# A change to a kernel

A Trainium2 kernel in Tile. Each change is traced through the code before it is run; then its result is given, and at the end why.

## The inputs

From the reference program:

~~~python
D_MODEL = 1024
BATCH = 1
SEQ = 512
DEPTH = 1
DEC_BATCH = 8
DEC_SEQ = 1
PAST_LEN = 1024
PAGE_SIZE = 128
HEAD_DIM = 64
NSA_HEADS = 8
NSA_KV = 2
NSA_REP = NSA_HEADS // NSA_KV
NSA_WIDTH = NSA_HEADS * HEAD_DIM
NSA_KV_WIDTH = NSA_KV * HEAD_DIM
CMP_LEN = 32
CMP_STRIDE = 16
SLC_BLOCK = 64
SLC_TOPK = 16
WINDOW = 512
MOBA_HEADS = 8
MOBA_WIDTH = MOBA_HEADS * HEAD_DIM
MOBA_BLOCK = 256
MOBA_TOPK = 3
N_BUCKETS = 32
MAX_EXACT = N_BUCKETS // 2
MAX_DISTANCE = 128
NSA_QBLOCK = 32
MOBA_QBLOCK = 16
LN_EPS = 1e-5
DEEPNORM_ALPHA = (2 * DEPTH) ** 0.25
DEEPNORM_BETA = (8 * DEPTH) ** -0.25
IN_WIDTHS = (NSA_WIDTH, NSA_KV_WIDTH, NSA_KV_WIDTH, NSA_KV_WIDTH, NSA_KV_WIDTH, NSA_KV_WIDTH, NSA_KV_WIDTH,
             3 * NSA_HEADS, NSA_WIDTH, MOBA_WIDTH, MOBA_WIDTH, MOBA_WIDTH, MOBA_WIDTH, D_MODEL, D_MODEL)
kernel_name = 'nsa_moba_gated_hybrid_step'
~~~

The reference program's inputs, by name, type and shape:

~~~text
x_prompt: float32 [1, 512, 1024]
x_sample: float32 [8, 1, 1024]
cache_nsa_cmp: float32 [80, 1, 128, 2, 2, 64]
cache_nsa_slc: float32 [80, 1, 128, 2, 2, 64]
cache_moba: float32 [80, 1, 128, 2, 8, 64]
state_nsa_win: float32 [1, 8, 512, 2, 2, 64]
page_table: int32 [8, 8]
c_prompt: float32 [1, 1024]
c_sample: float32 [8, 1024]
rel_bias: float32 [32, 16]
w_ada: float32 [1, 1024, 3072]
b_ada: float32 [1, 3072]
w_in: float32 [1, 1024, 5912]
phi_pos: float32 [1, 2, 32, 64]
phi_w1: float32 [1, 2, 2048, 64]
phi_b1: float32 [1, 2, 64]
phi_w2: float32 [1, 2, 64, 64]
phi_b2: float32 [1, 2, 64]
w_up_a: float32 [1, 512, 1024]
w_up_b: float32 [1, 512, 1024]
w_out: float32 [1, 1024, 1024]
ln_g: float32 [1, 1024]
ln_b: float32 [1, 1024]
~~~

## The kernel

This version passes the check below. Parts that the changes do not touch are left out, as marked.

~~~python
import math
from contextlib import ExitStack
import numpy as np
import concourse.bass as bass
from concourse import mybir
F32 = mybir.dt.float32
F32R = mybir.dt.float32r
I32 = mybir.dt.int32
AF = mybir.ActivationFunctionType
OP = mybir.AluOpType
AX = mybir.AxisListType.X
PSUM = bass.MemoryType.PSUM
DRAM = bass.MemoryType.DRAM
D = 1024
T = 512
NS = 8
NT = T + NS
HB = NT // 2
NPAGE = 64
NPHYS = 80
# ... lines 21 to 26 left out
COLS = (["kc", "vc", "ks", "kw", "vs", "vw"]
# ... lines 28 to 30 left out
FILLS = [["ks", "kw", "vs", "vw", "ag", "q0", "q1", "q2", "q3"],
         ["bq0", "bq1", "bq2"], ["bq3", "bv0"], ["bk0", "z0"], ["z1"], ["bv1", "bk1"], ["bv2", "bk2"], ["bv3", "bk3"],
         ["z2", "z3", "bz0", "m0"],
         ["bz1", "bz2", "bz3", "g0", "m1", "m2", "g1", "m3", "m4", "g2", "m5", "m6", "g3", "m7"]]
DEC_SHARE = [0.06, 0.12, 0.22, 0.34, 0.4, 0.45, 0.52, 0.57]
DEC, DEC_PACE = 50000.0, 0.7
PHIS = 32000.0
ATT = [20000] * 4 + [7500] * 4
SECOND = 3, 4, 6, 7
# ... lines 40 to 48 stand in the diff
D_ = 1024
SEQ = (COLS[:3]
       + [n for f in FILLS for i in f if i != "ks" for n in ([f"ma{i[1]}", f"mb{i[1]}"] if i[0] == "m" else
                                          [f"g{2 * int(i[1])}", f"g{2 * int(i[1]) + 1}"] if i[0] == "g" else [i])]
       + [n for c in range(8) for n in [f"up{c}"] + ([f"wo{c // 2 - 1}"] if c % 2 and c > 1 else [])]
       + ["wo3"])
KOUT = ["kc", "vc", "ks", "kw", "vs", "vw"] + [f"{n}{t}" for n in ("bk", "bv") for t in range(4)]
_C = {}
_n = 0
for _name, _w in (("ident", 128), ("seli", 10), ("rowmask", 1), ("ones", 1), ("p16", 1),
# ... lines 59 to 63 left out
NC0 = _C["gsum"][0]
NC2 = _C["maskn"][0]
# ... lines 66 to 83 left out
def _constants():
# ... lines 85 to 98 left out
    def put(name, a):
        lo, hi = _C[name]
# ... lines 101 to 128 left out
def f32(ap):
    return ap.bitcast(F32)
class Flow:
    def __init__(self, gen, total):
        self.gen, self.total, self.done, self.live = gen, total, 0.0, True
    def step(self):
# ... lines 135 to 140 left out
def merge(*flows):
    while True:
# ... lines 143 to 145 left out
        min(live, key=Flow.share).step()
def drain(g):
    for _ in g:
        pass
def build(tc, A, dbg=None):
# ... lines 151 to 157 stand in the diff
            eng = engs[0][turns[0] % len(engs[0])]
            turns[0] += 1
        (nc.gpsimd if eng == "p" else nc.vector).tensor_sub(out, x, f32(hi))
    def view(ap, off, dims):
        return bass.AP(tensor=ap.tensor, offset=ap.offset + off, ap=[ap.ap[0]] + dims)
    def dump(name, ap):
        if dbg is not None and name in dbg:
            nc.sync.dma_start(dbg[name], ap)
    with ExitStack() as es:
        def open_pool(stack, name, side="left"):
            return stack.enter_context(tc.tile_pool(name=name, bufs=1, side=side, reuse_waits="tile"))
# ... lines 169 to 172 left out
        ps = es.enter_context(tc.tile_pool(name="ps", bufs=1, space=PSUM))
        dram = es.enter_context(tc.tile_pool(name="dram", bufs=1, space=DRAM))
        def bank(tag, bufs):
            return ps.tile([128, 512], F32, name=tag, tag=tag, bufs=bufs)
        def p_d():
            return bank("d", 3)
        def p_s():
            return bank("s", 2)
        def p_pt():
            return bank("pt", 1)
        def p_o():
            return bank("o", 1)
        def p_e():
            return bank("e", 1)
        def row(tag, bufs=1):
            return kvp.tile([128, NT], F32, name=tag, tag=tag, bufs=bufs)
        def pair(tag, dtype):
            return kvp.tile([128, 2, NT], dtype, name=tag, tag=tag, bufs={"kd": 3, "v2": 2}[tag])
        class Feed:
# ... lines 192 to 203 left out
                    t = self.pool.tile([128, self.width], F32, name="raw", tag=self.tag + "r", bufs=self.nraw)
# ... lines 205 to 211 left out
            def split_to(self, u):
                while self.ns <= u and self.ns < len(self.units):
                    i, v = self.units[self.ns]
                    self.load_to(i)
                    if i in self.apart:
                        self.ns += 1
                        continue
                    src = v(self.raw[i])
                    n = int(np.prod(src.shape[1:]))
                    hl = self.pool.tile([128, 2, 512], F32R, name="hl", tag=self.tag + "hl", bufs=self.nhl)
                    h, l = hl[:, 0, :n], hl[:, 1, :n]
                    if len(src.shape) == 3:
                        h, l = (t.rearrange("p (a b) -> p a b", a=src.shape[1]) for t in (h, l))
                    nc.scalar.copy(h, src)
                    lo(l, src, h)
                    self.part[self.ns] = hl
                    self.ns += 1
# ... lines 229 to 252 left out
        W = Feed([w_item(n) for n in SEQ], rg, "w", 1024, NRAW, NHL)
        W.apart = {i for i, n in enumerate(SEQ) if n in ("kc", "vc", "ks") or n[0] == "g"}
# ... lines 255 to 258 left out
        cst0 = per.tile([128, NC0], F32, name="cst0")
        hTh = per.tile([128, 8, NT], F32R, name="hTh")
        hTl = per.tile([128, 8, NT], F32R, name="hTl")
        cs = per.tile([128, 8, 32], F32, name="cs")
        ptt = per.tile([1, NPAGE], I32, name="ptt")
        vidx = per.tile([128, NS], I32, name="vidx")
# ... lines 265 to 269 left out
        gd = per.tile([128, 3], F32, name="gd")
        ksn = per.tile([128, 2, NS], F32, name="ksn")
        ksm = per.tile([128, 4, NS], F32, name="ksm")
        szs = per.tile([128, 8, NS], F32, name="szs")
# ... lines 274 to 276 left out
        cstd = per.tile([128, NC2 - NC0], F32, name="cstd")
        zn = per.tile([128, NS, 32], F32, name="zn")
# ... lines 279 to 281 left out
        m_d = dram.tile([8, 128, 2, NT], F32, name="m_d")
        band_d = dram.tile([16, 128, 385], F32, name="band_d")
        y = yp.tile([128, 8, NT], F32, name="y", tag="y")
        def const(name, rows=128):
            a, b = _C[name]
            return cst0[:rows, a:b] if a < NC0 else cstd[:rows, a - NC0:b - NC0]
        ident, ones = const("ident"), const("ones")
        OWN = [slice(0, 64), slice(64, 128)]
        ph_es = es.enter_context(ExitStack())
        pp = open_pool(ph_es, "phi")
        st_es = es.enter_context(ExitStack())
        st = open_pool(st_es, "start", "right")
        y2 = y.rearrange("p a b -> p (a b)")
# ... lines 295 to 302 stand in the diff
        pos = pp.tile([128, 2, 8, 2], F32, name="pos")
        cc = pp.tile([128, 1], F32, name="cc")
        w2 = pp.tile([128, 192], F32, name="w2")
        w1h = pp.tile([128, 2, 8, 128], F32R, name="w1h")
        w1l = pp.tile([128, 2, 8, 128], F32R, name="w1l")
        w2h = pp.tile([128, 192], F32R, name="w2h")
        w2l = pp.tile([128, 192], F32R, name="w2l")
        xr = {}
        def load_x(j):
            if j < 8:
                if j < 4:
                    xr[j] = row(*(("ev", 2), ("z", 1), ("tmp", 1), ("ev", 2))[j])
                else:
                    xr[j] = st.tile([128, NT], F32, name="xr", bufs=4)
                nc.sync.dma_start(xr[j], A["xT"][j])
        def u_tile(dtype=F32R):
            return pp.tile([128, 2, 2048], dtype, name="u", tag="u", bufs=2)
        ss = {}
        def load_ada(j):
            if j >= 8 or j in ss:
                return
            if j % 2 == 0:
                ss["t"] = u_tile(F32)
            ss[j] = ss["t"][:, j % 2]
# ... lines 327 to 353 stand in the diff
                for k in range(4):
                    c = hf * 1024 + k * 256
                    mm(p[32 * k:32 * k + 32, :256], cs[:, hf * 4 + k], ss[j][:, c:c + 256], hf == 0, hf == 1)
            load_x(j + 3)
# ... lines 358 to 374 stand in the diff
            nc.gpsimd.memset(bc[:, :, 31:64], BIG)
            nc.gpsimd.memset(cv2, 0.0)
            nc.gpsimd.memset(zn, 0.0)
            p = p_e()
            mm(p[:16, :384], tabx[:, 0:16], e[:, E_BAND:E_CMP], True, True)
            bs = st.tile([16, 384], F32, name="bs")
            nc.vector.tensor_copy(bs, p[:16, :384])
            D["band"] = bs
            p = p_e()
            for m in range(15):
                mm(p[:, m * 8:m * 8 + 8], e[:, E_CMP + m * 128:E_CMP + m * 128 + 128], tabx[:, 0:8], True, True)
            nc.vector.tensor_copy(bc[:, :, 16:31], p[:, :120].rearrange("p (m h) -> p h m", h=8))
            p = p_e()
            mm(p[:, :194], tabx[:, 16:144], e[:, E_DEC:E_WIN], True, True)
            mm(p[:, 256:386], tabx[:, 144:272], e[:, E_DEC:E_DEC + 130], True, True)
            nc.vector.tensor_copy(bdn, p[:, :194])
            nc.vector.tensor_copy(bdm, p[:, 256:386])
        first, early_w = {}, {}
        def early_load(n):
            expect(n)
            raw = W.take(0)
            early_w[n] = []
            for hf in range(2):
                if n == "ks" and hf:
                    t = [kvp.tile([128, T], F32R, name="kl", tag="kl", bufs=3) for _ in range(2)]
                else:
                    t = pair("v2" if n == "kc" else "kd", F32R)
                    t = [t[:, x, :512] for x in range(2)]
# ... lines 403 to 435 stand in the diff
            per_u = 4 if M == 128 else 8
            for hf in range(8 // per_u):
                hl = W.use()
                for bk in range(2):
                    for kk in range(per_u):
                        k = hf * per_u + kk
                        for j, (x, hb) in enumerate(((0, hTh), (1, hTh), (0, hTl))):
# ... lines 443 to 447 left out
        HALF = [slice(0, HB), slice(HB, NT)]
        def evac(acc, name, tag=("ev", 2)):
            ev = row(*tag)
            for bk in range(2):
                nc.scalar.copy(ev[:, HALF[bk]], acc[bk][:, :HB])
# ... lines 453 to 455 left out
        def gen_k(name, keep, acc=None):
            ev = evac(acc or (yield from dense(name)), name)
            nc.gpsimd.tensor_copy(keep, ev[:, T:])
            kd = pair("kd", F32R)
            kl = kvp.tile([128, T], F32R, name="kl", tag="kl", bufs=3)
            for g in range(2):
                own, oth = OWN[g], OWN[1 - g]
                nc.scalar.copy(kd[own, g, :T], ev[own, :T])
                nc.vector.tensor_copy(kd[oth, g, :T], ev[own, :T])
                lo(kl[own], ev[own, :T], kd[own, g, :T], "p")
            K2[name] = kd, kl
        def gen_v(name, vi):
# ... lines 468 to 475 left out
            p = p_d()
            nc.tensor.transpose(p[:NS, :128], ev[:, T:], ident)
            nc.vector.tensor_copy(vnew[:, vi, :], p[:NS, :128])
# ... lines 479 to 482 left out
        def gen_gates():
            acc = yield from dense("ag", 24)
            tg = row("ev", 2)[:24]
            for bk in range(2):
                nc.scalar.activation(tg[:, HALF[bk]], acc[bk][:24, :HB], AF.Tanh, scale=0.5)
            p = p_d()
            for t in range(4):
                nc.tensor.transpose(p[:, t * 24:t * 24 + 24], tg[:, t * 128:t * 128 + 128], ident[:24, :24])
            nc.tensor.transpose(p[:NS, 96:120], tg[:, T:], ident[:24, :24])
            nc.vector.tensor_scalar(gp, p[:, :96].rearrange("p (t c) -> p t c", t=4), 0.5, 0.5, op0=OP.mult, op1=OP.add)
            gs = pp.tile([NS, 24], F32, name="gs")
            nc.vector.tensor_scalar(gs, p[:NS, 96:120], 0.5, 0.5, op0=OP.mult, op1=OP.add)
            for b in range(NS):
                r = b % 4 * 32 + b // 4 * 8
                nc.gpsimd.dma_start(gd[r:r + 8], gs[b:b + 1].rearrange("p (h c) -> p h c", c=3))
            for i in range(4):
                src = gp[:, i, :].rearrange("p (h c) -> p h c", c=3)[:, :, 0]
                if i == 0:
                    nc.vector.tensor_scalar(gc[:, 3, :], src, const("rowmask"), None, op0=OP.mult)
                else:
# ... lines 503 to 509 stand in the diff
            nc.gpsimd.tensor_copy(szs[:, idx, :], t[:, T:])
            nc.gpsimd.tensor_mul(y[:, idx, :T], y[:, idx, :T], t[:, :T])
        TM = {}
        TM_TAGS = ["kd"] * 3 + ["v2"] * 2 + ["m"] * 3
        MM_TAGS = ["m"] * 4 + ["kd"] * 3 + ["v2"]
        KEEP_TAGS = ["v2"] + ["m"] * 3
        def m_tile(dtype, tag):
            if tag != "m":
                return pair(tag, dtype)
            return D["fm"].tile([128, 2, NT], dtype, name="m", tag="m", bufs=7)
        def gen_m(c):
            if "fm" in D:
                t = TM[c] = m_tile(F32, TM_TAGS[c])
            for i, n in enumerate(("ma", "mb")):
                acc = yield from dense(f"{n}{c}")
                to = t[:, i] if "fm" in D else D["at"].tile([128, NT], F32, name="mg", bufs=2)
                for bk in range(2):
                    nc.scalar.activation(to[:, HALF[bk]], acc[bk][:, :HB], AF.Tanh, scale=0.5)
                if "fm" not in D:
                    nc.sync.dma_start(m_d[c][:, i], to)
                    D["put"] = c + 1
        def gen_gate(i):
            hf, kp = divmod(i, 2)
            if kp == 0:
                D["gate"] = p_s()
            p = D["gate"]
            raw = []
            for k in range(2):
                expect(f"g{2 * i + k}")
                raw.append(W.take())
# ... lines 540 to 542 left out
            if kp == 1:
                nc.scalar.copy(D["ga"][hf], p)
        def fill_cost(names):
            return max(1.0, sum(2 * DENSE if n[0] == "m" else 1000 if n[0] == "g" else 1700 if n == "ag" else 1 if n == "ks" else DENSE for n in names))
        def fills(names):
            for n in names:
                k = int(n[-1]) if n[-1].isdigit() else 0
                if n == "ks":
                    yield from gen_k(n, ksn[:, 0, :], first["ks"])
# ... lines 552 to 565 left out
                elif n[:2] == "bq":
                    yield from gen_q(n, 4 + k)
                elif n[:2] == "bz":
                    yield from gen_z(n, 4 + k)
                elif n[:2] == "bv":
                    yield from gen_v(n, 2 + k)
# ... lines 572 to 593 stand in the diff
                u = p_s()
                for l in range(8):
                    for j, (wa, x) in enumerate(((w1h, 0), (w1l, 0), (w1h, 1))):
                        r = rhs(kv, x, l)
                        o = u[:, :n + 2] if n == 64 else u[:, :n]
                        if len(r.shape) == 4:
# ... lines 600 to 602 left out
                us.append(u)
            if n == 64:
                c2 = pp.tile([128, 1], F32, name="c2")
                for kv in range(2):
                    nc.vector.tensor_copy(c2[OWN[kv]], us[kv][OWN[1 - kv], 65:66])
                    nc.vector.scalar_tensor_tensor(cc[OWN[kv]], us[kv][OWN[kv], 64:65], phib[OWN[kv], 0:1], c2[OWN[kv]],
                                                   op0=OP.add, op1=OP.add)
            bs = pp.tile([128, 257], F32, name="bsh")
            nc.gpsimd.memset(bs[:, n:n + 1], 0.0)
            nc.scalar.copy(bs[0:64, :n], us[0][64:128, :n])
            nc.scalar.copy(bs[64:128, :n], us[1][0:64, :n])
            xt = pp.tile([128, 256], F32, name="x")
            x = xt[:, :n]
            for kv in range(2):
                nc.vector.scalar_tensor_tensor(x[OWN[kv]], us[kv][OWN[kv], :n], cc[OWN[kv]], bs[OWN[kv], 1:n + 1],
                                               op0=OP.add, op1=OP.add)
            t1 = pp.tile([128, 256], F32, name="t1")
            D["last"] = nc.gpsimd.tensor_mul(t1[:, :n], x, x)
            nc.gpsimd.tensor_scalar(t1[:, :n], t1[:, :n], 0.044715, 1.0, op0=OP.mult, op1=OP.add)
            nc.gpsimd.tensor_mul(t1[:, :n], t1[:, :n], x)
            nc.scalar.activation(t1[:, :n], t1[:, :n], AF.Tanh, scale=GELU_C)
# ... lines 624 to 628 left out
        def phi_prompt(kc, vc):
            ut = []
            for kv, ev in enumerate((kc, vc)):
                u = u_tile()
                ut.append(u[:, :, 0:528].rearrange("p x (l n) -> p x l n", l=8))
                nc.scalar.copy(ut[kv][:, 0, :, 64:66], pos[:, kv])
                nc.vector.tensor_sub(ut[kv][:, 1, :, 64:66], pos[:, kv], f32(ut[kv][:, 0, :, 64:66]))
                eh = pp.tile([128, 2, 512], F32R, name="eh", tag="craw", bufs=2)
                nc.scalar.copy(eh[:, 0], ev[:, :T])
                lo(eh[:, 1], ev[:, :T], eh[:, 0])
                for x, cp in enumerate((nc.scalar.copy, nc.vector.tensor_copy)):
# ... lines 640 to 644 left out
            p = p_pt()
            for j, (wa, x) in enumerate(((w2h, 0), (w2l, 0), (w2h, 1))):
                mm(p[:, 0:64], wa[:, 0:128], gl[:, x, :64], j == 0, j == 2)
            for j, (x, wa) in enumerate(((0, w2h), (0, w2l), (1, w2h))):
                mm(p[:64, 64:128], gl[:, x, :64], wa[:, 128:192], j == 0, j == 2)
            yield 600
            x2 = pp.tile([128, 64], F32, name="x2")
            nc.scalar.activation(x2, p[:, 0:64], AF.Identity, scale=0.5, bias=phib[:, 1:2])
            nc.scalar.copy(ck2[:, 0, :], x2)
            lo(ck2[:, 1, :], x2, ck2[:, 0, :], "d")
            for g in range(2):
                rows = slice(g * 32, g * 32 + 32)
                nc.vector.scalar_tensor_tensor(cv2[rows, g], p[rows, 64:128], 0.5, b2v[rows], op0=OP.mult, op1=OP.add)
        craw, nraw = {}, [0]
        ckd = pp.tile([128, NS, 64], F32, name="ckd")
        cvd = pp.tile([128, 4, 128], F32, name="cvd")
# ... lines 661 to 668 stand in the diff
            us = [u_tile().rearrange("p x (q c) -> p x q c", q=16) for _ in range(2)]
            for ch in range(4):
                load_chunks(bp * 4 + ch + 1)
                raw = craw.pop(bp * 4 + ch)
                for kv in range(2):
                    src = raw[:, :, kv * 128:kv * 128 + 128]
                    dh, dl = (us[kv][:, x, ch * 4:ch * 4 + 4] for x in range(2))
                    nc.scalar.copy(dh, src)
                    lo(dl, src, dh)
# ... lines 678 to 680 left out
            p = p_pt()
            for j, (wa, x) in enumerate(((w2h, 0), (w2l, 0), (w2h, 1))):
                mm(p[:, 0:256], wa[:, 0:128], gl[:, x], j == 0, j == 2)
            for g in range(2):
                for j, (x, wb) in enumerate(((0, w2h), (0, w2l), (1, w2h))):
                    mm(p[:, 256 + g * 64:320 + g * 64], gl[:, x, g * 128:g * 128 + 128], wb[:, 128:192], j == 0, j == 2)
            yield 900
            for g in range(2):
                nc.scalar.activation(ckd[OWN[g], 2 * bp:2 * bp + 2],
                                     p[OWN[g], g * 128:g * 128 + 128].rearrange("p (b n) -> p b n", b=2),
                                     AF.Identity, scale=0.5, bias=phib[OWN[g], 1:2])
            nc.vector.scalar_tensor_tensor(cvd[:, bp].rearrange("p (g d) -> p g d", g=2),
                                           p[:, 256:384].rearrange("p (g d) -> p g d", g=2), 0.5,
                                           b2v[:, None, :].to_broadcast([128, 2, 64]), op0=OP.mult, op1=OP.add)
        def grp(i):
            return slice(32 * i, 32 * i + 32)
        def q_nsa(g):
            return view(y[OWN[g]], T, [[4, 2], [1, 4], [NT, 4]])
        def softmax(x, n, gate, pool):
            s = pool.tile([128, 4], F32, name="sst", bufs=2)
            nc.vector.tensor_reduce(s[:, 0:1], x[:, :n], axis=AX, op=OP.min)
            nc.scalar.activation(x[:, :n], x[:, :n], AF.Exp, scale=-1.0, bias=s[:, 0:1], accum_out=s[:, 1:2])
            nc.vector.reciprocal(s[:, 2:3], s[:, 1:2])
            nc.vector.tensor_scalar(x[:, :n], x[:, :n], s[:, 2:3], gate, op0=OP.mult, op1=OP.mult)
        def leave_out(d, v, n, op, weights, pool):
            s = pool.tile([128, 2], F32, name="lst")
            nc.vector.tensor_reduce(s[:, 0:1], v, axis=AX, op=op)
            nc.vector.scalar_tensor_tensor(d[:, :n], v, s[:, 0:1], weights, op0=OP.is_equal, op1=OP.mult)
            nc.vector.tensor_reduce(s[:, 1:2], d[:, :n], axis=AX, op=OP.max)
            nc.vector.tensor_scalar(d[:, :n], d[:, :n], s[:, 1:2], BIG, op0=OP.is_equal, op1=OP.mult)
        def new_scores(c, pool):
            pr = pool.tile([128, 128], F32, name="pr")
            nc.gpsimd.memset(pr, 0.0)
            for g in range(2):
                own = OWN[g]
                if c < 2:
                    nc.vector.tensor_mul(view(pr[own], g * 4, [[8, 2], [32, 4], [1, 4]]), q_nsa(g),
                                         view(ksn[own], c * NS, [[4, 2], [1, 4], [0, 4]]))
                else:
                    nc.vector.tensor_mul(view(pr[own], g, [[32, 4], [2, 8]]), y[own, 4:8, T:], ksm[own])
            p = p_e()
            mm(p[:, 0:1], pr, ones, True, True)
            nc.vector.tensor_add(snew[:, c:c + 1], p[:, 0:1], (bdm if c == 2 else bdn)[:, 128:129])
        def dec_cmp():
            for g in range(2):
                nc.vector.tensor_copy(view(zn[OWN[g]], g * 4, [[4 * 32 + 8, 2], [32, 4], [1, 4]]), q_nsa(g))
            p = p_e()
# ... lines 728 to 734 stand in the diff
            p = p_e()
            mm(p[:, :64], const("gsum"), xc, True, True)
            pg = pp.tile([128, 16, 4], F32, name="pg")
            nc.vector.tensor_copy(pg, p[:, :64].rearrange("p (j u) -> p j u", u=4))
            im = pp.tile([128, 14], F32, name="im")
            nc.vector.tensor_add(im, pg[:, 1:15, 0], pg[:, 1:15, 1])
            nc.vector.tensor_add(im, im, pg[:, 1:15, 2])
            nc.vector.scalar_tensor_tensor(im, im, 2.0, pg[:, 1:15, 3], op0=OP.mult, op1=OP.add)
            nc.vector.tensor_add(im, im, pg[:, 0:14, 3])
            leave_out(dn, im, 14, OP.min, const("w14"), pp)
            nc.vector.tensor_scalar(xc, xc, gd[:, 0:1], None, op0=OP.mult)
            p = p_e()
            nc.tensor.transpose(p[:64, :128], xc, ident)
            zc = f32(u_tile())[:, 0, :512].rearrange("p (a b) -> p a b", a=4)
            nc.gpsimd.memset(zc, 0.0)
            for b2 in range(2):
                nc.vector.tensor_copy(view(zc[OWN[b2]], b2 * 32, [[2 * 128 + 8, 2], [128 + 64, 2], [1, 8]]),
                                      view(p[:64], b2 * 32, [[8, 2], [64, 2], [1, 8]]))
            yield 200
            p = p_e()
            for bp in range(4):
                mm(p[:, :128], zc[:, bp], cvd[:, bp], bp == 0, bp == 3)
            nc.vector.tensor_copy(ocmp, p[:, :128])
            for c in range(2):
# ... lines 759 to 766 stand in the diff
            yield from phi_prompt(*kcvc)
            for bp in range(4):
                yield from phi_pair(bp)
                if bp == BAND_AT:
                    with tc.issue_after(D["last"].ins):
                        nc.gpsimd.dma_start(band_d[:, :, 0:384], D["band"].unsqueeze(1).to_broadcast([16, 128, 384]))
# ... lines 773 to 776 left out
        de_es = es.enter_context(ExitStack())
        de = open_pool(de_es, "de")
        at_es = es.enter_context(ExitStack())
        at = D["at"] = open_pool(at_es, "at", "right")
        Q2, BAND = {}, {}
        def prepare(pi):
            h0, hs = (pi, 4) if pi < 4 else (2 * pi, 1)
            bt = at.tile([128, 2, 256], F32, name="band", bufs=2)
            nc.sync.dma_start(bt, bass.AP(tensor=band_d.tensor, offset=band_d.offset + h0 * 128 * 385 + 127,
                                          ap=[[384, 128], [hs * 128 * 385, 2], [1, 256]]))
            BAND[pi] = bt
            for g in range(2):
                own, oth = OWN[g], OWN[1 - g]
                q2 = at.tile([128, T], F32R, name="q2", bufs=4)
                nc.scalar.copy(q2[own], y[own, pi, :T])
                nc.vector.tensor_sub(q2[oth], y[own, pi, :T], f32(q2[own]))
# ... lines 793 to 816 left out
        def score(j, i):
# ... lines 818 to 830 left out
            pt = at.tile([128, 512], F32, name="p", bufs=NP)
# ... lines 832 to 841 left out
            t = j.pt[gi] = at.tile([128, 512], F32, name="pp", bufs=NPP)
# ... lines 843 to 871 left out
            s2 = at.tile([128, 2, 8], F32, name="cst", bufs=2)
# ... lines 873 to 896 left out
        def step(j, extra=()):
# ... lines 898 to 900 left out
            for k in range(4):
                if j is not None:
                    seq.append((score, j, 3 - k))
                if b is not None and k:
                    seq.append((turn, b, k - 1))
                if a1 is not None and a1.g:
                    seq.append((value, (a0, a1), k))
                if extra:
                    f, arg = extra.pop(0)
                    seq.append((f, arg))
            if a1 is not None and a1.g and a1.last:
                seq.append((finish, a1))
# ... lines 913 to 915 left out
        def attend(pi):
# ... lines 917 to 919 left out
            for k, j in enumerate(js):
                ex = []
                if pi < 4 and k == 0:
                    ex = [(cmp_score, pi)]
                if pi < 4 and k == 1:
                    ex = [(cmp_turn, pi)]
                yield from step(j, ex)
# ... lines 927 to 936 stand in the diff
        def slcv_item(i):
            def fn(t):
                for k in range(2):
# ... lines 940 to 951 stand in the diff
            t = de.tile([128, 8, 128], F32, name="tp", bufs=2)
            for k0 in range(0, len(parts), 4):
                p = p_e()
                for k in range(4):
                    nc.tensor.transpose(p[:, k * 128:k * 128 + 128], parts[k0 + k], ident)
                if not moba:
                    nc.scalar.copy(t[:, k0:k0 + 4], p.rearrange("p (k r) -> p k r", k=4))
                for q in range(2 if moba else 0):
                    nc.scalar.copy(view(t, k0 * 128 + 32 * q, [[128, 4], [8, 4], [1, 8]]),
                                   view(p, 8 * q, [[128, 4], [32, 4], [1, 8]]))
            return t
        def new_p(x, col, name):
            d = de.tile([128, 8], F32, name="pnd")
            nc.vector.tensor_scalar(d, const(name), x[:, col:col + 1], None, op0=OP.mult)
            p = p_e()
# ... lines 967 to 970 left out
        def dec_a():
            xs = de.tile([128, 1026], F32, name="xs", tag="x")
            for hf in range(2):
                s = p_e()
                for q in range(2):
                    raw = C.take()
                    for b4 in range(4):
                        mm(s[grp(b4)], zn[:, 4 * q + b4], raw[:, b4 * 512:b4 * 512 + 512], q == 0, q == 1)
                    yield 1000
                nc.scalar.copy(xs[:, hf * 512:hf * 512 + 512], s)
# ... lines 981 to 985 left out
            for q in range(2):
                raw = C.take()
# ... lines 988 to 1009 left out
            for hf in range(2):
                s = p_e()
                for b in range(NS):
                    raw = C.take().rearrange("p (k t c) -> p t k c", k=4, t=4)
# ... lines 1014 to 1022 left out
            for q in range(2):
                on = p_e()
                raw = [C.take(), C.take()]
# ... lines 1026 to 1030 left out
                raw = C.take()
# ... lines 1032 to 1037 left out
        def dec_b():
# ... lines 1039 to 1070 left out
            for q in range(2):
                o = p_e()
                for k in range(8):
                    raw = C.take()
# ... lines 1075 to 1199 left out
        def samples(halves):
# ... lines 1201 to 1208 left out
            st = fin.tile([128, 6], F32, name="sbn")
# ... lines 1210 to 1231 left out
        def residual(p, tt, c0, n):
            c = slice(c0, c0 + n)
            u = row(*(("ev", 2) if c0 else (("z", "tmp")[tt % 2], 1)))[:, :n]
            add = nc.vector.tensor_add
            if c0 == 0:
                nc.scalar.copy(u, p)
                nc.gpsimd.tensor_mul(u, u, gb[:, c])
                add = nc.gpsimd.tensor_add
# ... lines 1240 to 1266 left out
        first = [p_s(), p_s(), p_pt(), p_o(), p_e()]
# ... lines 1268 to 1275 left out
        def load_second(i):
# ... lines 1277 to 1281 left out
            raw = rg.tile([128, 1024], F32, name="raw", tag="wr", bufs=NRAW)
# ... lines 1283 to 1302 left out
        for r in range(2):
            ln.append(rg.tile([128, D_], F32, name="ln", tag="wr", bufs=NRAW))
# ... lines 1305 to 1323 left out
def _prepare(inp):
    f = lambda a: np.ascontiguousarray(np.asarray(a))
    inp = {k: np.asarray(v) for k, v in inp.items()}
    cst, e = _constants()
# ... lines 1328 to 1332 left out
    d["tabx"] = f(np.concatenate([tab, np.tile(tab[:, :8], (1, 16)), tm], 1))
# ... lines 1334 to 1357 left out
    w1 = inp["phi_w1"][0].reshape(2, 2, 8, 2, 64, 64)
    w1 = w1.transpose(0, 3, 4, 2, 1, 5)
    w1 = np.stack([w1[0], w1[1][:, :, :, ::-1]], 2)
    d["w1"] = f(w1.reshape(128, 2 * 8 * 128))
    pos = inp["phi_pos"][0].reshape(2, 2, 8, 2, 64)
    d["pos"] = f(pos.transpose(3, 4, 0, 2, 1).reshape(128, 32))
    z = np.zeros((64, 128), np.float32)
    w2 = inp["phi_w2"][0]
    d["w2"] = f(np.concatenate([np.concatenate([np.tile(w2[0], (1, 2)), z], 0),
                                np.concatenate([z[:, :64], w2[1]], 0)], 1))
    d["phib"] = f(np.stack([inp["phi_b1"][0].reshape(128), np.tile(inp["phi_b2"][0, 0], 2)], 1))
# ... lines 1369 to 1388 left out
def kernel(**inputs):
# ... lines 1390 to 1394 left out
    A = {}
    for n, a in arrays.items():
        A[n] = nc.dram_tensor(n, a.shape, mybir.dt.from_np(a.dtype), kind="ExternalInput").ap()
    for n, shape in _OUTS.items():
        A[n] = nc.dram_tensor(n, shape, F32, kind="ExternalOutput").ap()
# ... lines 1400 to 1409 left out
    cp, cs = rows(k["kc"], k["vc"], 2)
    sp, ss = rows(k["ks"], k["vs"], 2)
# ... lines 1412 to 1416 left out
~~~

## The check

Each version is built for the chip and then run in the instruction-level simulator with its race detector on. The run must end, and the outputs must be finite and agree with the reference within bounds. A version can fail by a data race, a semaphore race, a deadlock, NaN or inf, wrong values, a read of memory that it has not written, or a refusal by the build. The simulator fills memory that was never written with NaN and refuses most reads of bytes that still belong to an earlier tile. Tile gives a tile its slot at its first write; tiles of one tag take their slots in the order in which the code first writes them, while other ready work may be reordered; a deadlock over slots is found when the kernel is built.

## Change 1, to the kernel above

~~~diff
--- before.py
+++ after.py
@@ -40,9 +40,12 @@
 LAST_HP = 1, 20, 40, 60, 1
 LIM = 0, 0, 384, 768, 0
 NORM_N = 512
-TABLES = 0
+TABLES = 1
 BAND_AT = 0
-E_FIRST = False
+E_FIRST = True
+SELI_K = 6
+W_FIRST = 2
+EARLY_AT = -1, 0, 1
 COPY_ENG = "ada"
 NRAW, NHL, CRAW, NP, NPP = 4, 3, 2, 5, 6
 LO_ENG = "dpdpd", "dp", "dpdpd"
@@ -151,7 +154,7 @@
     nc = tc.nc
     mmraw = nc.tensor.matmul
     def mm(out, lhsT, rhs, start, stop):
-        mmraw(out, lhsT, rhs, start=start, stop=stop, skip_group_check=True)
+        return mmraw(out, lhsT, rhs, start=start, stop=stop, skip_group_check=True)
     turns, engs = [0], [LO_ENG[0]]
     def lo(out, x, hi, eng=None):
         if eng is None:
@@ -295,8 +298,7 @@
         e, tabx = y2[:33, 0:NE], y2[:33, NE:NE + 272]
         cT = st.tile([128, 8, 9], F32, name="cT")
         bT = st.tile([128, 16], F32, name="bT")
-        s1 = st.tile([128, 8, 10], F32, name="s1")
-        sh = st.tile([128, 8, 10], F32, name="sh")
+        ssh = st.tile([128, 8, 2, 10], F32, name="ssh")
         pt16 = st.tile([128, NS], I32, name="pt16")
         phib = pp.tile([128, 2], F32, name="phib")
         b2v = pp.tile([128, 64], F32, name="b2v")
@@ -327,27 +329,6 @@
             for hf in range(2):
                 c = slice(hf * 1024, hf * 1024 + 1024)
                 ss["dma"] = nc.sync.dma_start(ss[j][:, c], A["ada_ss"][j][:, c])
-        nc.sync.dma_start(cT, A["cT"])
-        load_ada(0)
-        nc.sync.dma_start(cst0, A["cst"][:, :NC0])
-        nc.sync.dma_start(bT, A["bT"])
-        load_x(0)
-        if E_FIRST:
-            nc.sync.dma_start(tabx, A["tabx"])
-            nc.sync.dma_start(e, A["e"])
-        load_ada(1)
-        if not E_FIRST:
-            nc.sync.dma_start(tabx, A["tabx"])
-            nc.sync.dma_start(e, A["e"])
-        load_x(1)
-        load_ada(2)
-        load_x(2)
-        sc = st.tile([128, 8, 9], F32, name="sc")
-        nc.gpsimd.memset(cs, 0.0)
-        nc.gpsimd.memset(gd, 0.0)
-        nc.scalar.activation(sc, cT, AF.Tanh, scale=0.5)
-        nc.vector.scalar_tensor_tensor(sc, sc, 1.0, cT, op0=OP.add, op1=OP.mult)
-        nc.vector.tensor_scalar(cs[:, :, 0:9], sc, 0.5, None, op0=OP.mult)
         def ada(j):
             p = p_s()
             for hf in range(2):
@@ -358,17 +339,18 @@
             load_ada(j + 3)
             a = st.tile([128, 256], F32, name="a", bufs=2)
             nc.scalar.copy(a, p[:, :256])
-            p = p_pt()
-            mm(p[:, 0:10], a[:, 0:128], const("seli"), True, True)
-            mm(p[:, 16:26], a[:, 128:256], const("seli"), True, True)
-            nc.vector.tensor_scalar(s1[:, j, :], p[:, 0:10], bT[:, 8 + j:9 + j], 1.0, op0=OP.add, op1=OP.add)
-            nc.vector.tensor_scalar(sh[:, j, :], p[:, 16:26], bT[:, j:j + 1], None, op0=OP.add)
-            h = x = xr.pop(j)
-            nc.vector.tensor_scalar(h[:, :T], x[:, :T], s1[:, j, 0:1], sh[:, j, 0:1], op0=OP.mult, op1=OP.add)
-            nc.vector.tensor_mul(h[:, T:], x[:, T:], s1[:, j, 1:9])
-            nc.vector.tensor_add(h[:, T:], h[:, T:], sh[:, j, 1:9])
-            nc.scalar.copy(hTh[:, j], h)
-            lo(hTl[:, j], h, hTh[:, j])
+            for i in range(2):
+                D["seli"] = mm(p[:, 256 + i * 16:266 + i * 16], a[:, 128 - i * 128:256 - i * 128], const("seli"), True, True)
+            nc.vector.tensor_add(ssh[:, j], view(p, 256, [[16, 2], [1, 10]]), view(bT, j, [[8, 2], [0, 10]]))
+            x = xr.pop(j)
+            h = st.tile([128, NT], F32, name="h")
+            sh, s1 = (ssh[:, j, i] for i in range(2))
+            D["act"] = nc.scalar.activation(hTh[:, j, :T], x[:, :T], AF.Identity, scale=s1[:, 0:1], bias=sh[:, 0:1])
+            nc.vector.tensor_mul(h[:, T:], x[:, T:], s1[:, 1:9])
+            nc.vector.tensor_add(h[:, T:], h[:, T:], sh[:, 1:9])
+            nc.vector.tensor_copy(hTh[:, j, T:], h[:, T:])
+            nc.vector.tensor_scalar(h[:, :T], x[:, :T], s1[:, 0:1], sh[:, 0:1], op0=OP.mult, op1=OP.add)
+            D["dve"] = nc.vector.tensor_sub(hTl[:, j], h, f32(hTh[:, j]))
         D = {}
         def tables():
             nc.gpsimd.memset(bc[:, :, 0:16], 0.0)
@@ -403,33 +385,68 @@
                 nc.scalar.copy(t[0], HALVES[hf](raw))
                 lo(t[1], HALVES[hf](raw), t[0])
                 early_w[n].append(t)
-            first[n] = {"kc": [p_d, p_d], "vc": [p_d, p_o], "ks": [p_e, p_s]}[n]
-            first[n] = [f() for f in first[n]]
         def early_mm(n, k):
+            if k == SELI_K:
+                with tc.issue_after(D["seli"].ins):
+                    return early_mms(n, k)
+            early_mms(n, k)
+        def early_mms(n, k):
+            if k == 0:
+                first[n] = {"kc": [p_d, p_d], "vc": [p_d, p_o], "ks": [p_e, p_pt]}[n]
+                first[n] = [f() for f in first[n]]
             for bk in range(2):
                 for j, (x, hb) in enumerate(((0, hTh), (1, hTh), (0, hTl))):
                     mm(first[n][bk][:, :HB], early_w[n][k // 4][x][:, k % 4 * 128:k % 4 * 128 + 128], hb[:, k, bk * HB:bk * HB + HB],
                        k == 0 and j == 0, k == 7 and j == 2)
         EARLY = "kc", "vc", "ks"
+        nc.sync.dma_start(cT, A["cT"])
+        if E_FIRST:
+            nc.sync.dma_start(tabx, A["tabx"])
+            nc.sync.dma_start(e, A["e"])
+        load_ada(0)
+        nc.sync.dma_start(cst0, A["cst"][:, :NC0])
+        nc.sync.dma_start(bT, A["bT"])
+        load_x(0)
+        if not E_FIRST:
+            nc.sync.dma_start(tabx, A["tabx"])
+            nc.sync.dma_start(e, A["e"])
+        sc = st.tile([128, 8, 9], F32, name="sc")
+        nc.gpsimd.memset(cs, 0.0)
+        nc.gpsimd.memset(gd, 0.0)
+        nc.scalar.activation(sc, cT, AF.Tanh, scale=0.5)
+        nc.vector.scalar_tensor_tensor(sc, sc, 1.0, cT, op0=OP.add, op1=OP.mult)
+        nc.vector.tensor_scalar(cs[:, :, 0:9], sc, 0.5, None, op0=OP.mult)
+        nc.vector.tensor_scalar(bT[:, 8:16], bT[:, 8:16], 1.0, None, op0=OP.add)
+        if TABLES < 0:
+            tables()
+        for j in range(3):
+            if j:
+                load_ada(j)
+                load_x(j)
+            if EARLY_AT[j] < 0:
+                early_load(EARLY[j])
         for j in range(9):
             if j < 8:
                 ada(j)
             if j == TABLES:
                 tables()
-            if j < 3:
-                early_load(EARLY[j])
-            for i, n in enumerate(EARLY[:j]):
-                for k in range(j) if j == i + 1 else [j - 1]:
-                    early_mm(n, k)
-            if j == 3:
-                nc.sync.dma_start(cstd, A["cst"][:, NC0:NC2])
-                nc.sync.dma_start(pt16, A["pt16"])
-                nc.vector.tensor_scalar(vidx, pt16, 16.0, const("p16"), op0=OP.mult, op1=OP.add)
-                nc.sync.dma_start(phib, A["phib"])
-                nc.sync.dma_start(pos, A["pos"].rearrange("p (a b c) -> p a b c", a=2, b=8))
-                nc.sync.dma_start(ptt, A["pt"])
-                nc.sync.dma_start(w2, A["w2"])
-                nc.sync.dma_start(b2v, bass.AP(tensor=A["b2v"].tensor, offset=A["b2v"].offset, ap=[[0, 128], [1, 64]]))
+            for i, n in enumerate(EARLY):
+                if EARLY_AT[i] == j:
+                    early_load(n)
+            for i, n in enumerate(EARLY):
+                s = max(EARLY_AT[i], 0)
+                if j > s:
+                    for k in range(j) if j == s + 1 else [j - 1]:
+                        early_mm(n, k)
+        with tc.issue_after(ss["dma"].ins):
+            nc.sync.dma_start(cstd, A["cst"][:, NC0:NC2])
+            nc.sync.dma_start(pt16, A["pt16"])
+            nc.vector.tensor_scalar(vidx, pt16, 16.0, const("p16"), op0=OP.mult, op1=OP.add)
+            nc.sync.dma_start(phib, A["phib"])
+            nc.sync.dma_start(pos, A["pos"].rearrange("p (a b c) -> p a b c", a=2, b=8))
+            nc.sync.dma_start(ptt, A["pt"])
+            nc.sync.dma_start(w2, A["w2"])
+            nc.sync.dma_start(b2v, bass.AP(tensor=A["b2v"].tensor, offset=A["b2v"].offset, ap=[[0, 128], [1, 64]]))
         def dense(name, M=128):
             expect(name)
             acc = [p_d(), p_d()]
@@ -503,7 +520,7 @@
                     nc.vector.tensor_copy(gc[:, 3 - i, :], src)
         def gen_z(name, idx):
             acc = yield from dense(name)
-            t = row("z")
+            t = row(("z", "tmp")[idx % 2])
             for bk in range(2):
                 nc.scalar.activation(t[:, HALF[bk]], acc[bk][:, :HB], AF.Tanh, scale=0.5)
                 nc.vector.scalar_tensor_tensor(t[:, HALF[bk]], t[:, HALF[bk]], 1.0, acc[bk][:, :HB], op0=OP.add, op1=OP.mult)
@@ -572,22 +589,29 @@
                 else:
                     yield from gen_k(n, ksm[:, k, :])
         dyn = []
-        def load_page(out, name, k):
-            if len(dyn) < 8:
-                pv = nc.sync.value_load(ptt[0:1, k:k + 1], min_val=0, max_val=NPHYS - 1)
-            else:
-                with tc.issue_after(dyn[-8].ins):
-                    pv = nc.sync.value_load(ptt[0:1, k:k + 1], min_val=0, max_val=NPHYS - 1)
-            dyn.append(nc.sync.dma_start(out, A[name][bass.ds(pv, 1)].rearrange("a p c -> p (a c)")))
+        def load_pages(outs, name, k0, step=1):
+            with ExitStack() as after:
+                if len(dyn) >= 8:
+                    after.enter_context(tc.issue_after(dyn[-8].ins))
+                _, pages = nc.values_load_multi_w_load_instructions(
+                    ptt[0:1, k0:k0 + step * (len(outs) - 1) + 1:step], engines=(mybir.EngineType.SP,), min_val=0, max_val=NPHYS - 1,
+                    skip_runtime_bounds_check_because="a page table holds numbers of pages")
+            for out, page in zip(outs, pages):
+                dyn.append(nc.sync.dma_start(out, A[name][bass.ds(page, 1)].rearrange("a p c -> p (a c)")))
         def phi_start():
             for i in range(2):
                 raw = pp.tile([128, 1024], F32, name="craw", tag="craw", bufs=2)
-                nc.sync.dma_start(raw, A["w1"][:, i * 1024:i * 1024 + 1024])
+                with tc.issue_after(W.after.ins):
+                    nc.sync.dma_start(raw, A["w1"][:, i * 1024:i * 1024 + 1024])
                 r = raw.rearrange("p (l c) -> p l c", l=8)
-                nc.scalar.copy(w1h[:, i], r)
-                lo(w1l[:, i], r, w1h[:, i])
-            nc.scalar.copy(w2h, w2)
-            lo(w2l, w2, w2h)
+                with tc.issue_after(D["act"].ins):
+                    nc.scalar.copy(w1h[:, i], r)
+                with tc.issue_after(D["dve"].ins):
+                    lo(w1l[:, i], r, w1h[:, i])
+            with tc.issue_after(D["act"].ins):
+                nc.scalar.copy(w2h, w2)
+            with tc.issue_after(D["dve"].ins):
+                lo(w2l, w2, w2h)
         def units(n, rhs):
             us = []
             for kv in range(2):
@@ -661,8 +685,7 @@
         def load_chunks(i):
             while nraw[0] <= i and nraw[0] < 16:
                 t = pp.tile([128, 1024], F32, name="craw", tag="craw", bufs=2)
-                for j in range(4):
-                    load_page(t[:, j * 256:j * 256 + 256], "cmp", nraw[0] * 4 + j)
+                load_pages([t[:, j * 256:j * 256 + 256] for j in range(4)], "cmp", nraw[0] * 4)
                 craw[nraw[0]] = t.rearrange("p (j c) -> p j c", j=4)
                 nraw[0] += 1
         def phi_pair(bp):
@@ -728,7 +751,7 @@
             for b in range(NS):
                 mm(p[grp(b % 4), :64], zn[:, b], ckd[:, b], b < 4, b >= 4)
             yield 700
-            xc = pp.tile([128, 64], F32, name="xc")
+            xc = pp.tile([128, 64], F32, name="xc", tag="x2")
             nc.vector.tensor_add(xc, p[:, :64], bdn[:, 130:194])
             softmax(xc, 64, ones, pp)
             nc.vector.scalar_tensor_tensor(xc, xc, TINY, xc, op0=OP.is_ge, op1=OP.mult)
@@ -759,8 +782,11 @@
                 new_scores(c, pp)
             yield 500
         W.after = ss["dma"]
+        if W_FIRST:
+            W.after = ss["dma"]
+            W.split_to(W.used + W_FIRST)
+        phi_start()
         with tc.issue_after(W.after.ins):
-            phi_start()
             load_chunks(0)
         kcvc = [evac(first["kc"], "kc", ("z", 1)), evac(first["vc"], "vc", ("tmp", 1))]
         def phis():
@@ -927,10 +953,10 @@
             if pi == 7:
                 for _ in range(2):
                     yield from step(None)
-        def page_item(name, pages, width):
+        def page_item(name, firsts, width, step=1):
             def fn(t):
-                for i, k in enumerate(pages):
-                    load_page(t[:, i * width:i * width + width], name, k)
+                for i, k in enumerate(firsts):
+                    load_pages([t[:, c * width:c * width + width] for c in range(4 * i, 4 * i + 4)], name, k, step)
             return fn, 2048, [None]
         def plain_item(name, k):
             return (lambda t: nc.sync.dma_start(t, A[name][k])), 2048, [None]
@@ -940,12 +966,12 @@
                     nc.gpsimd.indirect_dma_start(out=t[:, k * 1024:k * 1024 + 1024], out_offset=None, in_=A["slcv"],
                                                  in_offset=bass.IndirectOffsetOnAxis(ap=vidx[:, 2 * i + k:2 * i + k + 1], axis=0))
             return fn, 2048, [None]
-        C = Feed([page_item("slck", [(4 * q + b4) * 8 + hf * 4 + k for b4 in range(4) for k in range(4)], 128)
+        C = Feed([page_item("slck", [(4 * q + b4) * 8 + hf * 4 for b4 in range(4)], 128)
                   for hf in range(2) for q in range(2)]
                  + [plain_item("wink", q) for q in range(2)]
-                 + [page_item("mobk", [b * 8 + hf * 4 + k for k in range(4)], 512) for hf in range(2) for b in range(NS)]
+                 + [page_item("mobk", [b * 8 + hf * 4], 512) for hf in range(2) for b in range(NS)]
                  + [i for q in range(2) for i in (slcv_item(2 * q), slcv_item(2 * q + 1), plain_item("winv", q))]
-                 + [page_item("mobv", [(4 * q + b4) * 8 + k for b4 in range(4)], 512) for q in range(2) for k in range(8)],
+                 + [page_item("mobv", [4 * q * 8 + k], 512, 8) for q in range(2) for k in range(8)],
                  de, "c", 2048, CRAW)
         C.apart = set(range(len(C.loads)))
         def turn_p(parts, moba=False):
~~~

### Trace

1. Hunks in order.
 - Constants: `TABLES = 1`, `E_FIRST = True`, new `SELI_K`, `W_FIRST`, `EARLY_AT`. `mm` now returns its instruction.
 - Start pool: `s1` and `sh` become `ssh` [128, 8, 2, 10]; the preamble moves down.
 - `ada`: the `p_pt` bank is gone, the seli products go to columns 256 to 281 of the `s` bank, and there is a new tile `h`.
 - Early products: banks are taken at `k == 0`, and ks moves from `s` to `pt`. Loads move, as does the small-constant block.
 - `gen_z` alternates tags `z` and `tmp`. `load_pages` replaces `load_page`, and `page_item` follows. `phi_start` gains `issue_after` blocks, `xc` takes tag `x2`, and `W.split_to` is called early.

2. Seli arithmetic. For i=0, `a[:, 128 - i * 128:256 - i * 128]` is columns 128:256, the former shift product, written to `p[:, 256:266]`. For i=1 it is columns 0:128, the former scale product, at `p[:, 272:282]`. `view(p, 256, [[16, 2], [1, 10]])` reads exactly those. `view(bT, j, [[8, 2], [0, 10]])` gives bT[j], then bT[8+j]. The former +1.0 comes from `tensor_scalar(bT[:, 8:16], ..., 1.0)`, once, before `ada(0)`. `sh, s1 = (ssh[:, j, i] ...)` then takes 0 as shift and 1 as scale. The values match.

3. Does a start flag in the shared bank destroy the 256 sums? The Trainium skill's PSUM page says that `first_mm` clears the written-bits of the bank and not its data, and only an unfinished group would suffer. The sums closed with `hf == 1`, and the seli products read `a`, which is copied from `p[:, :256]`, so they come after the copy. The second start clears bits of a finished product. The add has one PSUM input and one SBUF input, both fp32, which is legal. Columns 256 to 281 reach 1128 bytes of the 2048-byte bank.

4. hTh and hTl. ACT writes `hTh[:, j, :T]`; VectorE writes `hTh[:, j, T:]`, and `h` in both parts (`h[:, T:]`, then `h[:, :T]`). The last subtraction covers 520 columns, all written. ACT and VectorE may round `x*s+b` differently, because the ScalarE page gives ACT a single-rounding fma. Does that spoil the pair? No: lo is `h - hi` of the hi actually stored, so the sum is still h. Scale and bias as [128,1] operands are legal on ACT. `h` has one buffer, and the next j's writes wait for the subtraction's read.

5. Early loops. With `EARLY_AT = -1, 0, 1`, kc loads before the loop, vc after `ada(0)`, ks after `ada(1)`.
 - j=0: s is 0 and `j > s` is false, so no products.
 - j=1: kc and vc run k=0, and `hTh[:, 0]` is written by `ada(0)`. Ks only loads.
 - j=2: kc and vc run k=1; ks has s=1 and runs k=0,1.
 - j=5: all three run k=4.
 - j=8: all run k=7, with stop at `k == 7 and j == 2`.
 Each k occurs once. Weight tiles: kc takes two `v2` (2), vc two `kd`, ks one `kd` (3) and two `kl` (of 3). All fit.

6. Bank order. kc takes two `d`; vc takes the third `d` and `o`; ks takes `e` and `pt` at j=2. `tables()` runs at j=1 and takes `e` three times, ending in a copy each time, before ks first writes `e`. `ada` no longer uses `pt`, so ks can hold it from j=2. The two `s` banks are left to `ada`.

7. Could ks in `pt` deadlock phi? `phi_prompt` takes `p_pt()` for its second layer and must wait for the evacuation of ks. That evacuation needs an `ev` row (x0 and x3 are consumed by `ada`) and the finished ks products; neither needs phi's `pt` result. `gen_k` then wants a `kd` slot, freed by the early products, and a `kl` slot, of which early ks took two of 3. The merge lines are left out, but other ready work may be reordered and there is no dependency back. The suspicion closes on `gen_k(n, ksn[:, 0, :], first["ks"])`.

8. `issue_after(D["seli"].ins)` at k=6 is met at j=7, after `ada(7)` set the key. Those products follow `ada(7)`'s seli, which depends on `ss[7]` and an `s` bank and not on k=6. All edges point backward. `D = {}` stands before the first call of `ada`.

9. Preamble. `load_ada(0)`, x0, the kc weights, `load_ada(1)`, x1, `load_ada(2)`, x2; then `ada(j)` loads j+3. The `u` tag has two buffers, each for two j: j=4 is loaded in `ada(1)` after its matmuls, the last reads of the first tile. Rows: x0 and x3 in `ev`, x1 in `z`, x2 in `tmp`, as before. `tabx` and `e` are loaded before `tables()`.

10. Constant block, now after the loop. Are `cstd`, `phib`, `pos`, `ptt`, `w2` or `b2v` read earlier? `ada` reads `seli`, which the earlier code also read before `cstd` was loaded, so it lies in `cst0`; `tables` reads no `const`. `phi_start` reads `w2` later, and `load_chunks` reads `ptt` later. Writers come first.

11. Weights ahead. `W.split_to(W.used + 2)` makes at most three split units if `used` is the next unit; `NHL` is 3. The lines that define `used` are left out. At most three `hl` tiles and their raws (`NRAW` 4) are taken, in the order of later use. Apart units are skipped by `self.ns += 1`. No slot is overcommitted on the printed lines.

12. `phi_start` edges. ACT copies follow `D["act"]` and VectorE subtractions follow `D["dve"]`, both from `ada(7)`, which reads none of w1 or w2. A subtraction on GpSimd gets no edge from that block, but its data dependency on `w1h` is still tracked. `craw` order stays w1 half 0, half 1, chunk 0.

13. Pages. slck: four firsts, four pages each, outs 4i..4i+3 of width 128, giving (4q+b4)*8+hf*4+k as before. mobk: one first and four outs of 512. mobv: first 32q+k, step 8, giving (4q+b4)*8+k; the slice end for q=1, k=7 is 39+24+1=64, within `NPAGE`. Live registers: after `dyn[-8]` issues, seven pages may be pending and four are loaded, 11 against 8 before. The Trainium skill does not say how many registers SP has, nor whether the multi-load takes a stride of 8. That remains a build risk without a printed fault.

14. Tags. `xc` and `x2` are both [128, 64] F32; `x2` is last read in `phi_prompt`, before `dec_cmp` in program order. `gen_z` with odd idx uses `tmp`, same shape [128, NT]; vc's evacuated copy there is read only by `phi_prompt` and by the store in `evac`, so the wait ends.

15. Space. `ssh` is 640 bytes, as `s1` plus `sh` were; `h` adds 2080 bytes to the start pool, and `xc` gives back 256. The total cannot be formed.

16. Weighing. No certain fault. The remaining risks are refusals by the build: the strided multi-load with 11 live pages, and 2080 bytes of space. The riskiest new access is the seli products sharing the `s` bank, closed by `nc.scalar.copy(a, p[:, :256])` standing before them with `a` as their operand. The forecast is that the version passes.

Verdict before the run: it passes the check (chance of passing: 80 in 100).

### Result

The version passed the check.

## Why change 1 passed

A near version read memory that it had not written, or went out of bounds:

~~~text
RuntimeError: Attempt to read data for sbuf tensor cT_104 (id: 30) accessed memory that's uninitialized
~~~

From that version to this one (the hunks that bear on the fault; 13 others are left out):

~~~diff
--- before.py
+++ after.py
@@ -329,10 +330,4 @@
                 c = slice(hf * 1024, hf * 1024 + 1024)
                 ss["dma"] = nc.sync.dma_start(ss[j][:, c], A["ada_ss"][j][:, c])
-        sc = st.tile([128, 8, 9], F32, name="sc")
-        nc.gpsimd.memset(cs, 0.0)
-        nc.gpsimd.memset(gd, 0.0)
-        nc.scalar.activation(sc, cT, AF.Tanh, scale=0.5)
-        nc.vector.scalar_tensor_tensor(sc, sc, 1.0, cT, op0=OP.add, op1=OP.mult)
-        nc.vector.tensor_scalar(cs[:, :, 0:9], sc, 0.5, None, op0=OP.mult)
         def ada(j):
             p = p_s()
@@ -410,4 +411,11 @@
             nc.sync.dma_start(tabx, A["tabx"])
             nc.sync.dma_start(e, A["e"])
+        sc = st.tile([128, 8, 9], F32, name="sc")
+        nc.gpsimd.memset(cs, 0.0)
+        nc.gpsimd.memset(gd, 0.0)
+        nc.scalar.activation(sc, cT, AF.Tanh, scale=0.5)
+        nc.vector.scalar_tensor_tensor(sc, sc, 1.0, cT, op0=OP.add, op1=OP.mult)
+        nc.vector.tensor_scalar(cs[:, :, 0:9], sc, 0.5, None, op0=OP.mult)
+        nc.vector.tensor_scalar(bT[:, 8:16], bT[:, 8:16], 1.0, None, op0=OP.add)
         if TABLES < 0:
             tables()
~~~

The place most easily broken is the moved preamble. The diff takes `nc.sync.dma_start(cT, A["cT"])` from above `def ada(j)` and puts it below `EARLY = "kc", "vc", "ks"`. Its readers, `nc.scalar.activation(sc, cT, AF.Tanh, scale=0.5)` and the `scalar_tensor_tensor` that follows, must move below it. In the passing version they do: the `sc` block stands after the loads of `cT`, `cst0` and `bT`, and before the first `ada(j)`, which reads `cs`.

The near version kept that block just above `def ada(j)` while its preamble loads already stood further down. Tile tracks dependencies in the order in which the code traces accesses, so the activation had no earlier writer of `cT` to wait for. The later DMA could only be ordered after the read. The message names exactly this tensor: "Attempt to read data for sbuf tensor cT_104 (id: 30) accessed memory that's uninitialized". The reader is likely the activation, which is the first to read `cT`; the message does not name it.

The rule is the check's own, confirmed by the message: memory must be written before an ordinary instruction such as this activation reads it. The new `tensor_scalar(bT[:, 8:16], ..., 1.0, ...)` obeys it too, standing after `nc.sync.dma_start(bT, A["bT"])` and before the addition in `ada` that reads `bT`.

On a chip. No chip run of this version is shown, and a pass in the simulator leaves that open.

The trace in hindsight. The forecast was right. Step 2 and step 10 came closest to deciding it: step 2 places the +1.0 on `bT` before `ada(0)`, and step 10 asks for earlier readers of the moved constants. Neither they nor step 9, which walks the preamble, sets the `cT` load against the `sc` activation, where the near version failed. The result settles, for the build and the simulator, the doubts of steps 13 and 15: eleven live page numbers, the strided load and 2080 bytes for `h` are accepted. Step 11 rested on left-out lines of `Feed`, and step 7 partly on the left-out merge.

To carry over. When a change moves a load past function definitions, list every reader of the loaded tile and check that each is traced after it, because Tile orders a read only after writes already traced.
